# Two-layer transformer trunk with attention and a sixteen-expert mixture

A Trainium2 kernel in Tile, and a series of changes to it. Each change is traced through the code, then its result is given.

Each of the two layers runs an attention part (even or odd), a router, moe, a layer norm and a gated output part. After the first two, weight pieces are loaded in PLAN order by `fetch` on the sync queue, mostly into the 36 [128, 1024] "wt" slots of wp, and `take` hands a piece out, fetching until it is there. In moe seven units of two or four experts pass through gate_up, act, act_T, down and scatter: TensorE multiplies into "w" banks, ScalarE and VectorE split each result of down into a "whi"/"wlo" pair in wsp, and scatter adds it into the four acc banks. A block under `tc.If(rv > 0)` runs `overflow()` after unit 4's gate and up work. Tile derives the semaphores and slot waits from reads and writes, and `tc.issue_after` adds order on one engine.

## The inputs

The reference program's inputs, by name, type and shape:

~~~text
x: float32 [1, 256, 1024]
p: float32 [2, 1, 256, 256]
rel_bias: float32 [32, 4]
router_w: float32 [1024, 16]
even_w_in: float32 [1, 1024, 3072]
even_w_out: float32 [1, 1024, 1024]
even_lambda: float32 [1, 4, 64]
even_diff_norm: float32 [1, 128]
even_ret_norm: float32 [1, 128]
odd_w_in: float32 [1, 1024, 3088]
odd_b_forget: float32 [1, 16]
odd_w_out: float32 [1, 1024, 1024]
ln_mix_g: float32 [2, 1024]
ln_mix_b: float32 [2, 1024]
ln_ffn_g: float32 [2, 1024]
ln_ffn_b: float32 [2, 1024]
moe_w_gate: float32 [2, 16, 1024, 512]
moe_w_up: float32 [2, 16, 1024, 512]
moe_w_down: float32 [2, 16, 512, 1024]
ple_proj: float32 [2, 256, 1024]
ple_gate: float32 [2, 1024, 1024]
~~~

## The kernel

This version passes the check below. Parts that the changes do not touch are left out, as marked.

~~~python
import math
from contextlib import ExitStack
import numpy as np
import concourse.bass as bass
import concourse.tile as tile
from concourse import mybir
from concourse._compat import with_exitstack
F32 = mybir.dt.float32
FR = mybir.dt.float32r
BF = mybir.dt.bfloat16
F16 = mybir.dt.float16
I32 = mybir.dt.int32
U32 = mybir.dt.uint32
AF = mybir.ActivationFunctionType
OP = mybir.AluOpType
AX = mybir.AxisListType
XSLOT = (0, 1, 4), (3, 0, 4)
D = 1024
S = 256
FF = 512
NE = 16
CAP = 64
ALPHA = 4.0 ** 0.25
EPS = 1e-5
UP = 1024.0
LAM_INIT = 0.8 - 0.6 * math.exp(-0.3 * 0)
NEG = -1e30
DEPTH = 2
NBUF = 18
CUT = 2
NSPL = 4
PPAT = 5
FIXED, LIGHT = 6, 32
UNITS = [(0, 1), (2, 3), (4, 5), (6, 7), (8, 9), (12, 13, 14, 15), (10, 11)]
LAST = len(UNITS) - 1
PLACES = {20: "split", 21: "split", **{j + i: n for j in (14, 37, 58) for i, n in enumerate((0, 1, "late"))}, 79: 0, 22: 2}
EARLY = [("pg", DEPTH - 1, 0, 0), ("pg", DEPTH - 1, 0, 1), ("pg", DEPTH - 1, 1, 0)]
def moe_steps(l):
    def down(p, fh=(0, 1)):
        return [("d", l, e, h) for h in fh for e in UNITS[p]]
    out = []
    for p in range(len(UNITS)):
        out += [(n, l, e, kh) for n in ("g", "u") for kh in range(2) for e in UNITS[p]]
        if p:
            out += down(p - 1)
        if p == PPAT:
            out.append(("pp", l, 0))
    for fh in range(2):
        out += down(LAST, (fh,))
        if l == DEPTH - 1 and fh == 0:
            out += EARLY
    out.append(("pp", l, 1))
    i = out.index(("u", l, 2, 1))
    return out[:i] + out[i + 2:i + 8] + out[i:i + 2] + out[i + 8:]
def plan():
    out = []
    for l in range(DEPTH):
        if l == 0:
            cols = [0, 512, 1536, 1024, 2048, 2560]
            out += [("ein", c, kh) for c in cols for kh in range(2)]
        else:
            def qk(g):
                return [("oqk", g, kh) for kh in range(2)]
            def v(h):
                return [("ov", h, kh) for kh in range(2)]
            out += qk(0) + v(0) + qk(1) + v(1) + qk(2) + qk(3)
        out += [("wo", l, kh, nh) for kh in range(2) for nh in range(2)]
        out += moe_steps(l)
        out += [k for k in [("pg", l, nh, kh) for nh in range(2) for kh in range(2)] if k not in EARLY]
    return out
PLAN = plan()
NCHUNK = len(PLAN)
def stored():
    moe = [(n, l, e, h) for l in range(DEPTH) for e in range(NE) for n in "gud" for h in range(2)]
    return moe + [k for k in PLAN if k not in set(moe)]
STORED = stored()
AT = {k: i for i, k in enumerate(STORED)}
PLACE = {}
for _l in range(DEPTH):
    _i = PLAN.index(("g", _l, 0, 0))
    for _j, _p in PLACES.items():
        if (_l, _j) != (DEPTH - 1, 79):
            PLACE[_i + _j] = _p
def piece(inp, key):
    n = key[0]
    def kn(w, k0, c0, nk=4, nc=512):
        return w[k0 * 128:(k0 + nk) * 128, c0:c0 + nc].reshape(nk, 128, nc).transpose(1, 0, 2)
# ... lines 88 to 107 left out
class Blocks:
    def __init__(self, parts):
        self.n = 8 // len(parts)
        self.parts = [t.rearrange("p (k t) -> p k t", k=self.n) for t in parts]
    def __getitem__(self, at):
        p, k, t = at
        i = (k.start if isinstance(k, slice) else k) // self.n
        k = slice(k.start - i * self.n, k.stop - i * self.n) if isinstance(k, slice) else k - i * self.n
        return self.parts[i][p, k, t]
def t5_buckets():
    d = np.maximum(np.arange(256), 1).astype(np.float32)
    large = 16 + (np.log(d / np.float32(16)) / np.float32(math.log(8)) * np.float32(16)).astype(np.int32)
    large = np.minimum(large, 31)
    dist = np.arange(256)
    return np.where(dist < 16, dist, large)
C_ID, C_ONE, C_STR, C_CT, C_ST, C_J, C_STAY = 0, 128, 256, 384, 512, 640, 768
# ... lines 124 to 154 left out
P_MG, P_MB, P_FG, P_FB, P_DG, P_RG, P_BF, P_RW, P_WF, P_END = 0, 16, 32, 48, 64, 65, 66, 67, 323, 579
def params(inp):
    p = np.zeros((128, P_END), np.float32)
    def col(a):
        return a.reshape(2, 8, 128).transpose(2, 0, 1).reshape(128, 16)
# ... lines 160 to 172 left out
def trunk(ctx: ExitStack, tc, w, xT_d, pT_d, prm_d, rows_d, rb_d, cst_d, e_d, dt_d, out):
    nc = tc.nc
    PE, ACT, DVE, POOL = nc.tensor, nc.scalar, nc.vector, nc.gpsimd
    const = ctx.enter_context(tc.tile_pool(name="const", bufs=1))
    big = ctx.enter_context(tc.tile_pool(name="big", bufs=1))
    wp = ctx.enter_context(tc.tile_pool(name="wp", bufs=NBUF * CUT))
    wsp = ctx.enter_context(tc.tile_pool(name="wsp", bufs=NSPL))
    small = ctx.enter_context(tc.tile_pool(name="small", bufs=2))
    psum = ctx.enter_context(tc.tile_pool(name="psum", bufs=4, space=bass.MemoryType.PSUM))
    dram = ctx.enter_context(tc.tile_pool(name="dram", bufs=1, space=bass.MemoryType.DRAM))
    def bank(tag, dt=F32):
        return psum.tile([128, 512], dt, name=tag, tag=tag)
    ahead = {}
    pos = [0]
    def room(n=4):
        return [wp.tile([128, 2048 // CUT], F32, name="wt", tag="wt") for _ in range(n * CUT // 4)]
    def quarters(t):
        return [x[:, j:j + 512] for x in t for j in range(0, x.shape[-1], 512)]
    ranked = {}
    def source(key, c):
        if key[0] in ("g", "u", "d") and key[2] >= FIXED:
            l = key[1]
            of = w[(l * NE + FIXED) * 6:(l + 1) * NE * 6].rearrange("(x j) p c -> x j p c", j=6)
            if callable(ranked[l]):
                ranked[l] = ranked[l]()
            return of[bass.ds(ranked[l][key[2] - FIXED], 1), "gud".index(key[0]) * 2 + key[3], :, c]
        return w[AT[key], :, c]
    def fetch(n=1):
        for _ in range(n):
            i = pos[0]
            if i >= NCHUNK:
                return
            place = PLACE.get(i)
            if place == "split":
                t = [wsp.tile([128, 512], F32, name="wt", tag=g) for g in ("whi", "wlo") for _ in range(2)]
            elif place is None:
                t = room(2 if PLAN[i][0] == "pp" else 4)
            elif place == "late":
                t = [late[0].tile([128, 2048], F32, name="wt", tag="late")]
            else:
                t = [slot(XSLOT[PLAN[i][1]][place], "wt", shape=(128, 2048))]
            c = 0
            for part in t:
                n = part.shape[-1]
                m = 512 if PLAN[i][0] == "d" and PLAN[i][2] in UNITS[LAST] and PLAN[i][3] else n
                for j in range(0, n, m):
                    nc.sync.dma_start(out=part[:, j:j + m], in_=source(PLAN[i], slice(c + j, c + j + m)))
                c += n
            t = quarters(t)
            ahead[PLAN[i]] = t
            pos[0] += 1
    def take(key, drop=True):
        while key not in ahead:
            fetch()
        return ahead.pop(key) if drop else ahead[key]
    late = [None]
    stay = const.tile([128, C_END - C_STAY], F32, name="stay")
    prm = const.tile([128, P_END], F32, name="prm")
    def slot(i, name, dt=F32, shape=(128, 8, S)):
        return big.tile(list(shape), dt, name=name, tag=f"s{i}")
    tmp = slot(2, "tmp", shape=(128, 2048))
    lam_p = tmp[:, 1024:1280]
    em = tmp[0:33, 1280:1664]
    bt = tmp[0:4, 1664:2048]
    cst = tmp[:, 1280:2048]
    rb = const.tile([33, 4], F32, name="rb")
    scr = dram.tile([4, 384], F32, name="scr")
# ... lines 240 to 242 left out
    for i in range(2):
        ahead[PLAN[i]] = quarters(room())
    pos[0] = 2
    for k in range(8):
        if k < 2 or k % 2 == 0:
            k2 = slice(k, k + (2 if k else 1) - k % 2)
            nc.sync.dma_start(out=x0[:, k2, :], in_=xT_d[:, k2, :])
        c = (k % 4) * 512
        nc.sync.dma_start(out=ahead[PLAN[k // 4]][k % 4], in_=w[AT[PLAN[k // 4]], :, c:c + 512])
    nc.sync.dma_start(out=rb, in_=rb_d)
    nc.sync.dma_start(out=em, in_=e_d)
    mhalf = const.tile([128, 8], F32, name="mhalf")
    DVE.memset(mhalf, -0.5)
    warm = const.tile([128, 1], F32, name="warm")
    def preload(after=None):
        with tc.issue_after(after.ins) if after else ExitStack():
            ACT.activation(warm, mhalf[:, 0:1], AF.Exp)
    preload()
    def staying(c, n):
        return stay[:, c - C_STAY:c - C_STAY + n]
# ... lines 263 to 265 left out
    identr = const.tile([128, 128], FR, name="identr")
    ident = identr.bitcast(F32)
    sob = const.tile([128, 256], BF, name="sob")
    onesb, strictb = sob[:, 0:128], sob[:, 128:256]
    rc = const.tile([128, 16], F32, name="rc")
    def centred(l):
        t = wsp.tile([128, 512], F32, name="rt", tag="wlo")
# ... lines 273 to 283 left out
    def rsqrt(out_, in_):
        return POOL.tensor_tensor(out_, in_, mhalf[:, 0:in_.shape[-1]], op=OP.pow)
    def split(hi, lo, src, after=None, eng=None, first=None):
        with tc.issue_after(first.ins) if first else ExitStack():
            i = ACT.activation(hi, src, AF.Copy)
        with tc.issue_after(after.ins) if after else ExitStack():
            return i, (eng or DVE).tensor_tensor(lo, src, hi, op=OP.subtract)
    parted, held = {}, []
    def part(key, j, *how):
        if (key, j) not in parted:
            if held and not how:
                how = held.pop(0)
            parted[key, j] = wsplit(take(key, drop=j == 3)[j], *how)
        return parted[key, j]
    def prepare(keys, n=NSPL):
        for i in range(n):
            part(keys[i // 4], i % 4)
    def early(keys, after):
        for key in keys:
            for j in range(4):
                t = wp.tile([128, 2048 // CUT], FR, name="wf", tag="wt")
                hi, lo = t[:, 0:512], t[:, 512:1024]
                after = split(hi, lo, take(key, drop=j == 3)[j], after[1], None, after[0])
                parted[key, j] = hi, lo
        return after
    def wsplit(src, *how):
        hi = wsp.tile([128, 512], FR, name="whi", tag="whi")
        lo = wsp.tile([128, 512], FR, name="wlo", tag="wlo")
        split(hi, lo, src, *how)
        return hi, lo
    def mm3(o, wa, wb, start, stop):
        for i, (p, q) in enumerate(((0, 0), (1, 0), (0, 1))):
            PE.matmul(o, lhsT=wa[p], rhs=wb[q], start=start and i == 0, stop=stop and i == 2, skip_group_check=True)
    def halves(o):
        return [o[:, 0:256], o[:, 256:512]]
# ... lines 319 to 330 left out
    def proj_tok(banks, keys, x2, then={}):
        for k in range(8):
            w2 = part(keys[k // 4], k % 4)
            for tt in range(2):
                mm3(banks[tt], [t[:, k, tt * 128:(tt + 1) * 128] for t in x2], w2, k == 0, k == 7)
            if k in then:
                then[k]()
    def layer_norm_T(acc, dst, g0, b0, two, n2=None, residual=None, parts=None, copies=None, parting=None):
        st = [small.tile([128, 2, 6], F32, name="lnst") for _ in range(2)]
        pw = []
        m2 = small.tile([128, 2, 2], F32, name="lnmv", bufs=1)
        v2, r2, nm = [small.tile([128, 2], F32, name=n, bufs=1) for n in ("lnve", "lnrs", "lnnm")]
        def bn(tt, nh):
            DVE.bn_stats(st[tt][:, nh, :], acc[tt][nh])
# ... lines 345 to 352 left out
        def shift(tt):
            DVE.tensor_scalar(nm[:, tt:tt + 1], m2[:, tt, 0:1], r2[:, tt:tt + 1], -1.0, op0=OP.mult, op1=OP.mult)
        def scaled(tt, nh, o, eng):
            if eng is ACT:
                return ACT.activation(o, acc[tt][nh], AF.Identity, bias=nm[:, tt:tt + 1], scale=r2[:, tt:tt + 1])
            return DVE.tensor_scalar(o, acc[tt][nh], m2[:, tt, 0:1], r2[:, tt:tt + 1], op0=OP.subtract, op1=OP.mult)
        def own(tt):
            return [two.tile([128, 512], F32, name="tok", tag=("a", "aT", "sT", "sT")[2 * tt + nh], bufs=1 + tt)
                    for nh in range(2)]
        def scale(tt, tok, engs):
            shift(tt)
            for nh in range(2):
                scaled(tt, nh, tok[nh], engs[nh])
            return tok
        def transposed(src, j):
            pt = bank("w").rearrange("p (b t) -> p b t", b=4)
            for b in range(4):
                PE.transpose(pt[:, b, :], src[j][:, b * 128:(b + 1) * 128], ident)
            return pt
# ... lines 372 to 389 left out
            def evac(k, o):
                g, be = prm[:, g0 + k:g0 + k + 1], prm[:, b0 + k:b0 + k + 1]
                if o is ACT:
                    return ACT.activation((dst if k else parts[0])[:, k, :], pts[k], AF.Identity, bias=be, scale=g)
                return DVE.tensor_scalar(dst[:, k, :], pts[k], g, be, op0=OP.mult, op1=OP.add)
            def low(k, o):
                return o.tensor_tensor(parts[1][:, k, :], dst[:, k, :], parts[0][:, k, :], op=OP.subtract)
# ... lines 397 to 435 left out
        z = [two.tile([128, 512], F32, name="tok", tag="sT") for _ in range(2)]
# ... lines 437 to 453 left out
        def upper(tt, tok, nh, after):
            with tc.issue_after(after.ins):
                ACT.activation(n2[0][:, tt, nh * 512:(nh + 1) * 512], tok[nh], AF.Copy)
        def lower(tt, tok, nh, eng):
            c = slice(nh * 512, (nh + 1) * 512)
            return eng.tensor_tensor(n2[1][:, tt, c], tok[nh], n2[0][:, tt, c], op=OP.subtract)
# ... lines 460 to 463 left out
        def finish(after):
            for nh in range(2):
                upper(1, z, nh, after)
            for j in range(2):
                turn(1, z, j, ACT)
            def rest(behind):
                for nh in range(2):
                    with tc.issue_after(behind):
                        i = lower(1, z, nh, DVE)
                return i.ins
            return rest
        return lt, r2[:, 1:2], finish
    def logits_T(w32, xs, tiles=((0, S),)):
# ... lines 477 to 484 left out
        t = wsp.tile([128, 512], F32, name="lgT", tag="whi")[:, 0:256]
        return t, DVE.tensor_copy(t, o[:, 0:256])
    def even(x2, y2, acc):
        with ExitStack() as es:
            one = es.enter_context(tc.tile_pool(name="ev1", bufs=1))
            two = es.enter_context(tc.tile_pool(name="ev2", bufs=2))
            dt = one.tile([128, 4, 256], F32, name="dt")
# ... lines 492 to 519 left out
            def a_scores(h):
                t = two.tile([128, 2, 384], F32, name="t")
# ... lines 522 to 530 left out
                nm = two.tile([128, 2, 2], F32, name="nm")
                DVE.tensor_reduce(nm[:, 1, :], t[:, :, 0:256], axis=AX.X, op=OP.max, negate=True)
                DVE.tensor_reduce(nm[:, 0, :], t[:, :, 256:384], axis=AX.X, op=OP.max, negate=True)
                rs = two.tile([128, 2, 2], F32, name="rs")
# ... lines 535 to 538 left out
                ri = two.tile([128, 2, 2], F32, name="ri", bufs=4)
                DVE.reciprocal(ri, rs)
                co = two.tile([128, 2], F32, name="co")
# ... lines 542 to 553 left out
            def tok(c0, then={}):
                keys = [("ein", c0, kh) for kh in range(2)]
                bk = [bank("acc") for _ in range(2)]
                proj_tok(bk, keys, x2, then)
                return bk
# ... lines 559 to 561 left out
            lsum = one.tile([128, 2], F32, name="lsum")
            lscr = two.tile([128, 2, 384], F32, name="t")[:, 0, 0:64]
# ... lines 564 to 567 left out
            lexp = one.tile([128, 2], F32, name="lexp")
            ACT.activation(lexp, lsum, AF.Exp)
            nlam = one.tile([128, 1], F32, name="nlam")
            DVE.tensor_tensor(nlam, lexp[:, 1:2], lexp[:, 0:1], op=OP.subtract)
            DVE.tensor_scalar(nlam, nlam, LAM_INIT, None, op0=OP.subtract)
            bias = one.tile([128, 4, 384], F32, name="bias")
# ... lines 574 to 613 left out
            sT = one.tile([128, 4, 384], F32, name="sT", tag="bias")
# ... lines 615 to 625 left out
            def pv(src, v, tt, h, o):
                q = slice(h * 128, (h + 1) * 128)
                PE.matmul(o[:, q], lhsT=src[tt], rhs=v[:, 0, q], start=True, stop=tt == 0)
                if tt:
                    PE.matmul(o[:, q], lhsT=src[2], rhs=v[:, 1, q], start=False, stop=True)
            yh, yl = slot(2, "yh", FR), slot(4, "yl", FR)
            y2.extend((yh, yl))
            gs = one.tile([128, 2], F32, name="gs")
# ... lines 634 to 644 left out
            def a_val(tt):
# ... lines 646 to 648 left out
                ms = two.tile([128, 4], F32, name="ms")
                y = two.tile([128, 512], F32, name="ya", tag="t")
                for h in range(4):
                    ACT.activation(y[:, 0:128], o[:, h * 128:(h + 1) * 128], AF.Square, accum_out=ms[:, h:h + 1])
                ra = two.tile([128, 4], F32, name="ra")
                for h in range(4):
                    DVE.tensor_copy(ra[:, h:h + 1], apT[h][1][:, tt, 0:1])
                v = two.tile([128, 4], F32, name="v")
# ... lines 657 to 659 left out
                sc = two.tile([128, 4], F32, name="sc")
# ... lines 661 to 666 left out
            def b_val(tt):
# ... lines 668 to 670 left out
                st = two.tile([128, 4, 6], F32, name="bst")
                mv = two.tile([128, 4, 2], F32, name="bmv")
# ... lines 673 to 676 left out
                v = two.tile([128, 4], F32, name="bv")
                DVE.tensor_scalar(v, mv[:, :, 1], EPS, None, op0=OP.add)
                sc = two.tile([128, 4], F32, name="bsc")
                rsqrt(sc, v)
                y = two.tile([128, 512], F32, name="ya", tag="t")
# ... lines 682 to 686 left out
            ya = [a_val(tt) for tt in range(2)]
            def between(tt):
                to_yT(ya[tt], 0, gs[:, 0:1], tt)
                b_val(tt)
# ... lines 691 to 703 left out
    def whole(x2, *pieces):
        x = Blocks(room())
        for eng, k0, k1 in pieces:
            eng.tensor_tensor(x[:, k0:k1, :], *[t[:, k0:k1, :].bitcast(F32) for t in x2], op=OP.add)
        return x
    def out_proj(l, x, y2, acc, kh, nh, k0=0, k1=4):
        if not acc:
            for tt in range(2):
# ... lines 712 to 725 left out
    def odd(x2, x, y2, acc):
        with ExitStack() as es:
            one = es.enter_context(tc.tile_pool(name="od1", bufs=1))
            two = es.enter_context(tc.tile_pool(name="od2", bufs=2))
            mask = one.tile([128, 256], BF, name="mask")
            POOL.memset(mask[:, 0:128], 0.0)
            DVE.tensor_scalar(mask[:, 128:256], strictb, -NEG, None, op0=OP.mult)
            sel = one.tile([96, 16], BF, name="sel")
# ... lines 734 to 736 left out
            def forget():
# ... lines 738 to 740 left out
                az, mz = [two.tile([128, 384], F32, name="z", tag="p", bufs=4)[0:96, 0:256] for _ in range(2)]
# ... lines 742 to 748 left out
                part = two.tile([128, 384], BF, name="z", tag="p", bufs=4)[0:96, 0:256]
# ... lines 750 to 754 left out
            cum3 = one.tile([96, 256], BF, name="cum3")
# ... lines 756 to 766 left out
            def qk_proj(g, then={}):
# ... lines 768 to 770 left out
                q = two.tile([128, 2, 256], F32, name="qT")
                k = two.tile([128, 2, 256], F32, name="kT")
# ... lines 773 to 775 left out
            def scores(g, b, q, k):
# ... lines 777 to 783 left out
                for i in range(2):
# ... lines 785 to 790 left out
                    nm = two.tile([128, 2], F32, name="nm", bufs=4)
                    p = two.tile([128, 384], F32, name="p", bufs=4)
# ... lines 793 to 795 left out
                    rs = two.tile([128, 2], F32, name="rs", bufs=4)
# ... lines 797 to 799 left out
                    ri = two.tile([128, 2], F32, name="ri", bufs=4)
# ... lines 801 to 830 left out
            def s1(i):
                pr[i] = scores(i // 2, i % 2, *qk[i // 2][:2])
            def t(i):
                turn(pr[i])
            def s2(i):
                values_T(i // 2, i % 2, pr.pop(i))
            def qk_next(g):
                prepare([("oqk", g, kh) for kh in range(2)])
            def v_next(vh):
                prepare([("ov", vh, kh) for kh in range(2)])
            def o_next(kh, nh):
                prepare([("wo", 1, kh, nh)])
            def o(kh, nh, k0, k1):
                out_proj(1, x, y2, acc, kh, nh, k0, k1)
# ... lines 845 to 874 left out
    def router(l, lt, rstd, finish, keep, residual, two):
# ... lines 876 to 879 left out
        def new(shape, name, dt=F32):
            return small.tile([128] + shape, dt, name=name, bufs=1)
# ... lines 882 to 921 left out
        M = keep.tile([128, 2, 16], BF, name="r_M")
# ... lines 923 to 930 left out
        pos = keep.tile([128, 2, 16], F32, name="r_pos")
# ... lines 932 to 935 left out
        NS = NE - FIXED
        tmp = two.tile([128, 512], F32, name="r_tmp", tag="a", bufs=1)
# ... lines 938 to 942 left out
        rank = keep.tile([128, 16], U32, name="r_rank")
        spos = keep.tile([128, 2, 16], F32, name="r_spos")
        def arranged(out, in_):
            DVE.tensor_tensor(prod, perm[:, None].to_broadcast([128, 2, NS, NS]),
                              in_[:, :, None, FIXED:].to_broadcast([128, 2, NS, NS]), op=OP.mult)
            DVE.tensor_reduce(out[:, :, FIXED:], prod, axis=AX.X, op=OP.add)
        def order(behind):
            with tc.issue_after(behind):
                DVE.tensor_copy(load, cnt)
                DVE.scalar_tensor_tensor(key[:, 0, 0:NS], load[:, FIXED:], 16.0, i16[:, 0:NS], op0=OP.mult, op1=OP.subtract)
            DVE.tensor_scalar(key[:, 1, 0:NS], key[:, 0, 0:NS], -1.0, None, op0=OP.mult)
            for i in range(2):
                DVE.max(out=far[:, i, :], in_=key[:, i, 0:NS])
                DVE.max_index(out=rank[:, i * (NS - 4):i * (NS - 4) + 8], in_max=far[:, i, :], in_values=key[:, i, 0:NS])
            ranked[l] = lambda: nc.values_load_multi_w_load_instructions(
                rank[0:1, 0:NS], engines=[mybir.EngineType.SP], min_val=0, max_val=NS - 1,
                skip_runtime_bounds_check_because="indices of the largest of so many")[1]
            DVE.tensor_tensor(perm, i16[:, None, 0:NS].to_broadcast([128, NS, NS]),
                              rank[:, 0:NS, None].to_broadcast([128, NS, NS]), op=OP.is_equal)
            DVE.tensor_copy(spos[:, :, 0:FIXED], pos[:, :, 0:FIXED])
            arranged(spos, pos)
        def later():
# ... lines 965 to 974 left out
            gate = keep.tile([128, 2, 16], F32, name="r_gate")
            DVE.tensor_tensor(gate, eq[:, :, 0, :], eq[:, :, 1, :], op=OP.add)
            sgate = keep.tile([128, 2, 16], F32, name="r_sgate")
# ... lines 978 to 983 left out
            fm = small.tile([1, 16], F32, name="r_fm")
            DVE.tensor_tensor(fm, load[0:1], cap[0:1], op=OP.is_gt)
            fi = keep.tile([1, 1], I32, name="r_fi")
# ... lines 987 to 992 left out
    def moe(l, hT, n2, acc, keep, two, xs, residual, *lt):
# ... lines 994 to 996 left out
            xg, sl, aT, sT, gsl = {}, {}, {}, {}, {}
            last = []
            def gather(q):
                sl[q] = two.tile([128, 2, 8 * CAP], F16, name="sel", tag="a" if q else "aT", bufs=1)[:, :, 0:4 * CAP]
                xg[q] = slot(xs, "xg")
                return select(q, sl[q])
            def together(q):
                us = UNITS[2 * q:2 * q + 2]
                return [us[0] + us[1]] if len(us) == 2 and us[1] == (us[0][-1] + 1, us[0][-1] + 2) else us
            def select(q, sel):
                c = 0
                for es in together(q):
                    n, p = len(es), pos if q == 0 else spos
                    s = LIGHT if es in UNITS and n == 4 else CAP
                    for tt in range(2):
                        i = DVE.tensor_tensor(sel[:, tt, c:c + n * s].rearrange("p (e s) -> p e s", e=n),
# ... lines 1013 to 1015 left out
                return i
            def rows(q, kbs):
                xt, sel = xg[q], sl[q]
                n = 128 * len(UNITS[2 * q:2 * q + 2])
                os = {kb: bank("w").rearrange("p (b s) -> p b s", b=2)[:, :, 0:n] for kb in kbs}
                for tj in ((0, 1, 2), (3,)):
                    for kb, b, i in [(kb, b, i) for kb in kbs for b in range(2) for i in tj]:
                        tt, j, k = i // 2, i % 2, 2 * kb + b
                        PE.matmul(os[kb][:, b, :], lhsT=n2[j][:, tt, k * 128:(k + 1) * 128], rhs=sel[:, tt, 0:n],
                                  start=b == 0 and i == 0, stop=i == 3, skip_group_check=True)
                for kb in kbs:
                    o = os[kb]
                    for b in range(2):
                        k = 2 * kb + b
                        g, be = prm[:, g0 + k:g0 + k + 1], prm[:, b0 + k:b0 + k + 1]
                        if kb % 2:
                            DVE.tensor_scalar(xt[:, k, 0:n], o[:, b, :], g, be, op0=OP.mult, op1=OP.add)
                        else:
                            ACT.activation(xt[:, k, 0:n], o[:, b, :], AF.Identity, bias=be, scale=g)
            def back(q, after=None):
                nonlocal og, sgate, fi
                if q == 0:
                    with tc.issue_after(after):
                        og, sgate, fi = later()
                s32 = two.tile([128, 2, 4 * CAP], F32, name="sel", tag="a", bufs=1)
                select(q, s32)
                o = bank("w").rearrange("p (b t) -> p b t", b=2)
                sg = bank("w")
                us = UNITS[2 * q:2 * q + 2]
                for b in range(len(us)):
                    for tt in range(2):
                        c = slice(b * 128, (b + 1) * 128)
                        PE.transpose(o[:, b, tt * 128:(tt + 1) * 128], s32[:, tt, c], ident)
                        PE.matmul(sg[:, 16 * b:16 * b + 16], lhsT=s32[:, tt, c], rhs=sgate[:, tt, :],
                                  start=tt == 0, stop=tt == 1, skip_group_check=True)
                st = two.tile([128, 2, 256], FR, name="sT")
                DVE.tensor_copy(st[:, 0:len(us)], o[:, 0:len(us)])
                sT[q] = st
                gg = two.tile([128, 2], F32, name="gg")
                if len(together(q)) < len(us):
                    for i in range(2):
                        r, c = slice(64 * i, 64 * i + 64), us[0][i]
                        DVE.tensor_scalar(gg[r], sg[r, c:c + 19:18], 1.0 / ALPHA, None, op0=OP.mult)
                else:
                    for b, es in enumerate(us):
                        n = 128 // len(es)
                        for i, e in enumerate(es):
                            r = slice(n * i, n * i + n)
                            DVE.tensor_scalar(gg[r, b:b + 1], sg[r, 16 * b + e:16 * b + e + 1], 1.0 / ALPHA, None, op0=OP.mult)
                gsl[q] = gg
            def gate_up(p, between, amid=None):
                ps = {}
                for n in ("g", "u"):
                    if n == "u" and between:
                        between()
                    ps[n] = o = bank("w")
                    ws = {}
                    for kh in range(2):
                        for i, e in enumerate(UNITS[p]):
                            ws[i, kh] = take((n, l, e, kh))
                    for k in range(8):
                        if n == "g" and k == 4 and amid:
                            amid()
                        for i in range(len(UNITS[p])):
                            m = 128 // len(UNITS[p])
                            c = (p % 2) * 128 + m * i
                            PE.matmul(o[m * i:m * i + m, :], lhsT=xg[p // 2][:, k, c:c + m],
                                      rhs=ws[i, k // 4][k % 4], start=k == 0, stop=k == 7)
                return ps
            def act(ps):
                a = two.tile([128, FF], F32, name="a", bufs=1)
                ACT.activation(a, ps["g"], AF.Silu)
                DVE.tensor_tensor(a, a, ps["u"], op=OP.mult)
                return a
            def act_T(p, a):
                pt = bank("w")
                for f in range(4):
                    PE.transpose(pt[:, f * 128:(f + 1) * 128], a[:, f * 128:(f + 1) * 128], ident)
                t = two.tile([128, 4, 128], F32, name="aT", bufs=1)
                DVE.tensor_copy(t.rearrange("p f s -> p (f s)"), pt)
                aT[p] = t
            def down(p):
                ws = {}
                for fh in range(2):
                    for i, e in enumerate(UNITS[p]):
                        ws[i, fh] = take(("d", l, e, fh))
                ob = [bank("w") for _ in range(2)]
                steps = [(f, nh, i) for f in range(4) for nh in range(2) for i in range(len(UNITS[p]))]
                m = 128 // len(UNITS[p])
                if p == LAST:
                    steps.sort(key=lambda s: (s[0] // 2, s[2]))
                for f, nh, i in steps:
                            PE.matmul(ob[nh][m * i:m * i + m, :], lhsT=aT[p][:, f, m * i:m * i + m],
                                      rhs=ws[i, f // 2][2 * (f % 2) + nh],
                                      start=f == 0, stop=f == 3)
                y2 = []
                gg = gsl[p // 2][:, p % 2:p % 2 + 1]
                for nh in range(2):
                    yh, yl = [wsp.tile([128, 512], FR, name=n, tag=n) for n in ("whi", "wlo")]
                    with ExitStack() as es:
                        if last:
                            for i in last:
                                es.enter_context(tc.issue_after(i.ins))
                        last[:] = (ACT.activation(yh, ob[nh], AF.Copy, scale=gg),
                                   DVE.scalar_tensor_tensor(yl, ob[nh], gg, yh, op0=OP.mult, op1=OP.subtract))
                    y2.append((yh, yl))
                return y2
            def scatter(p, y2):
                for nh in range(2):
                    for tt in range(2):
                        for i in range(2):
                            j = PE.matmul(acc[tt][nh], lhsT=sT[p // 2][:, p % 2, tt * 128:(tt + 1) * 128],
                                          rhs=y2[nh][i], start=False,
                                          stop=p == LAST and i == 1, skip_group_check=True)
                return j
            def overflow():
                T = two.tile
# ... lines 1133 to 1135 left out
                for j in range(4):
                    o = bank("w").rearrange("p (b t) -> p b t", b=2)
                    hT.append(wsp.tile([128, 2, S], F32, name="ohT", tag="wlo"))
                    for b in range(2):
# ... lines 1140 to 1144 left out
                        ACT.activation(hT[j][:, b, :], o[:, b, :], AF.Identity, bias=prm[:, b0 + k:b0 + k + 1],
                                       scale=prm[:, g0 + k:g0 + k + 1])
                pieces = w[0:DEPTH * NE * 6].rearrange("(x j) p (k c) -> x j p k c", j=6, k=4)
                downs = w.rearrange("x p (r c) -> x p r c", r=4)
                with tc.For_i(0, 4 * NE) as it:
                    e, f = [nc.s_assert_within(v, 0, m, skip_runtime_bounds_check_because="of 64 steps, four to an expert")
                            for v, m in ((it >> 2, NE - 1), (it & 3, 3))]
                    gu = {}
                    for j in range(4):
                        gu[j] = wsp.tile([128, 4, 128], F32, name="ow", tag="whi")
# ... lines 1155 to 1162 left out
                    for i in range(2):
                        for k in range(8):
                            PE.matmul(o[:, i * S:(i + 1) * S], lhsT=gu[2 * i + k // 4][:, k % 4, :], rhs=hT[k // 2][:, k % 2, :],
                                      start=i == 0 and k == 0, stop=k == 7, skip_group_check=True)
                    at = T([128, S], F32, name="oa", tag="a", bufs=1)
                    ACT.activation(at, o[:, 0:S], AF.Silu)
                    DVE.tensor_tensor(at, at, o[:, S:2 * S], op=OP.mult)
                    DVE.tensor_tensor(at, at, ob[:, 0:S], op=OP.mult)
                    for nh in range(2):
                        wt = wsp.tile([128, 512], F32, name="ow", tag="whi")
# ... lines 1173 to 1176 left out
            def pp(half, pT, ppT):
                wpp = take(("pp", l, half))
                out = []
                if l == DEPTH - 1:
                    for tt in range(2):
                        pb = bank("w")
                        for k in range(2):
                            PE.matmul(pb, lhsT=pT[:, k, tt * 128:(tt + 1) * 128], rhs=wpp[k], start=k == 0, stop=k == 1)
                        out.append((ppT.rearrange("p (t h q) s -> p t h (q s)", t=2, h=2)[:, tt, half, :], pb))
                    return out
                for kb in (2 * half, 2 * half + 1):
                    pb = bank("w").rearrange("p (b t) -> p b t", b=2)
                    for b in range(2):
                        for k in range(2):
                            c = (2 * kb + b) % 4 * 128
                            PE.matmul(pb[:, b, :], lhsT=wpp[k][:, c:c + 128], rhs=pT[:, k, :],
                                      start=k == 0, stop=k == 1, skip_group_check=True)
                    out.append((ppT[:, 2 * kb:2 * kb + 2, :], pb))
                return out
            def broadcast():
                gb = slot(XSLOT[l][0], "gb", shape=(128, 2, 2, 512))
                for j, p in enumerate((P_FG, P_FB)):
                    for nh in range(2):
# ... lines 1200 to 1204 left out
                return gb
            gb = None
            chosen = gather(0)
            behind = rest(chosen.ins)
            rows(0, (0, 1))
            order(behind)
            for p in range(len(UNITS)):
                ps = gate_up(p, (lambda: act_T(0, a)) if p == 1 else
                             None if p % 2 else lambda: back(p // 2, chosen.ins),
                             None if p else lambda: rows(0, (2, 3)))
                a = act(ps)
                if p:
                    y2 = down(p - 1)
                    act_T(p, a)
                    scatter(p - 1, y2)
                if p == LAST and l == DEPTH - 1:
                    last[:] = early(EARLY, last)
                if p % 2 and p < LAST:
                    gather(p // 2 + 1)
                    rows(p // 2 + 1, (0, 1))
                    rows(p // 2 + 1, (2, 3))
                if p == 4:
                    fetch(11)
                    rv = nc.values_load(fi, min_val=0, max_val=1)
                    with tc.If(rv > 0):
                        overflow()
                if p == 5 and l + 1 < DEPTH:
                    centred(l + 1)
                if p == 5 and l == DEPTH - 1:
                    gb = broadcast()
                if p == PPAT:
                    pT = slot(XSLOT[l][1], "pT", shape=(128, 2, S))
                    nc.gpsimd.dma_start(out=pT, in_=pT_d[l])
                    ppT = keep.tile([128, 8, S], F32, name="ppT", tag="late")
                    for o in pp(0, pT, ppT):
                        DVE.tensor_scalar(*o, 0.5, None, op0=OP.mult)
            with tc.issue_after(scatter(LAST, down(LAST)).ins):
                return ppT, pp(1, pT, ppT), gb
    def ple(l, h2T, h22, ppT):
        x2 = slot(3, "xh", FR), slot(0, "xl", FR)
        x0 = Blocks(room())
        def gates(nh):
            keys = [("pg", l, nh, kh) for kh in range(2)]
            gb = [bank("acc") for _ in range(2)]
            proj_T([o for t in gb for o in halves(t)], keys, h22, 4)
            return gb
        def mix(g, nh, b):
            blk = slice(4 * nh + b, 4 * nh + b + 2)
            x = x0[:, blk, :]
            ACT.activation(x, g.rearrange("p (b t) -> p b t", b=2), AF.Tanh, scale=0.5)
            DVE.scalar_tensor_tensor(x, x, 1.0, ppT[:, blk, :], op0=OP.add, op1=OP.mult)
            DVE.tensor_tensor(x, x, h2T[:, blk, :], op=OP.add)
            split(*[t[:, blk, :] for t in x2], x)
        for nh, key in ((0, ("pg", l, 1, 0)), (1, ("oqk", 0, 0))):
            gb = gates(nh)
            prepare([key])
            for i, g in enumerate(gb):
                mix(g, nh, 2 * i)
        return x2, x0
    def ple_out(l, toks, after, h22, pp, gb):
        fetch(4)
        h, xs = [[t for _ in range(2) for t in room(2)] for _ in range(2)]
        pp = pp.rearrange("p (t h q) s -> p t h (q s)", t=2, h=2)
        def at(ts, tt, nh):
            c = 2 * tt + nh
            m = ts[0].shape[-1] // 512
            return ts[c // m][:, c % m * 512:(c % m + 1) * 512]
        for nh in range(2):
            for tt in range(2):
                o = at(h, tt, nh)
                with tc.issue_after(after.ins):
                    POOL.tensor_tensor(o, toks[tt][nh], gb[:, 0, nh, :], op=OP.mult)
                POOL.tensor_tensor(o, o, gb[:, 1, nh, :], op=OP.add)
        def mix(g, tt, nh, c, eng=DVE):
            x = at(xs, tt, nh)[:, c]
            ACT.activation(x, g, AF.Tanh, scale=0.5)
            DVE.scalar_tensor_tensor(x, x, 1.0, pp[:, tt, nh, c], op0=OP.add, op1=OP.mult)
            eng.tensor_tensor(x, x, at(h, tt, nh)[:, c], op=OP.add)
            nc.sync.dma_start(out=out[tt * 128:(tt + 1) * 128, 512 * nh + c.start:512 * nh + c.stop], in_=x)
        quarter = [slice(0, 256), slice(256, 512)]
        units = [[(tt, slice(0, 512)) for tt in range(2)], [(tt, c) for tt in range(2) for c in quarter]]
        for nh in range(2):
            keys = [("pg", l, nh, kh) for kh in range(2)]
            gs = [bank("w" if i > 1 else "acc")[:, 0:u[1].stop - u[1].start] for i, u in enumerate(units[nh])]
            ws = {}
            for k in range(8):
                ws[k] = part(keys[k // 4], k % 4)
                steps = [(k, tt, i, j) for tt in range(2) for i in range(3) for j, u in enumerate(units[nh])
                         if u[0] == tt] if k < 5 else \
                    [(kk, u[0], i, j) for j, u in enumerate(units[nh]) for kk in range(5, 8) for i in range(3)] \
                    if k == 7 else []
                for kk, tt, i, j in steps:
                    PE.matmul(gs[j], lhsT=h22[i % 2][:, kk, tt * 128:(tt + 1) * 128], rhs=ws[kk][i // 2][:, units[nh][j][1]],
                              start=kk == 0 and i == 0, stop=kk == 7 and i == 2, skip_group_check=True)
            if nh == 0:
                prepare([("pg", l, 1, 0)])
            for i, (g, u) in enumerate(zip(gs, units[nh])):
                mix(g, u[0], nh, u[1], POOL if nh and i < 2 else DVE)
    x2 = slot(0, "xh", FR), slot(1, "xl", FR)
    for k0, k1 in ((0, 1), (1, 2), (2, 4), (4, 6), (6, 8)):
        split(*[t[:, k0:k1, :] for t in (*x2, x0)])
    for l in range(DEPTH):
        acc, y2 = [], []
        (even if l == 0 else odd)(*((x2,) if l == 0 else (x2, x0)), y2, acc)
        with ExitStack() as es:
            keep = es.enter_context(tc.tile_pool(name=f"mk{l}", bufs=1))
            two = es.enter_context(tc.tile_pool(name=f"mo{l}", bufs=2))
# ... lines 1312 to 1317 left out
            def residual(i0, i1):
                for i in range(i0, i1):
                    tt, k = i // 8, i % 8
                    if len(z2) == tt:
                        z2.append([bank("acc") for _ in range(2)])
                    PE.matmul(z2[tt][k // 4][:, (k % 4) * 128:(k % 4 + 1) * 128],
                              lhsT=hT[:, k, tt * 128:(tt + 1) * 128], rhs=ident, start=k % 4 == 0, stop=False,
                              skip_group_check=True)
# ... lines 1326 to 1330 left out
            toks = layer_norm_T(acc, h2T, P_FG + 8 * l, P_FB + 8 * l, two, parts=h22, copies=copies,
                         parting=lambda j, *how: part(("pg", l, 0, 0), j, *how))
            if l < DEPTH - 1:
                x2, x0 = ple(l, h2T, h22, ppT)
            else:
                ple_out(l, *toks, h22, ppT, gb)
def kernel(**inputs):
# ... lines 1338 to 1341 left out
    arrays = {
        "in_w_dram": np.stack([piece(inp, k) for k in STORED]),
        "in_xT_dram": inp["x"][0].T.reshape(8, 128, S).transpose(1, 0, 2),
        "in_pT_dram": inp["p"][:, 0].transpose(0, 2, 1).reshape(DEPTH, 2, 128, S).transpose(0, 2, 1, 3),
        "in_prm_dram": params(inp),
        "in_rows_dram": inp["even_lambda"][0].reshape(-1),
# ... lines 1348 to 1354 left out
    args = [nc.dram_tensor(k, v.shape, mybir.dt.from_np(v.dtype), kind="ExternalInput").ap() for k, v in arrays.items()]
    args.append(nc.dram_tensor("out_0_dram", (S, D), F32, kind="ExternalOutput").ap())
# ... lines 1357 to 1361 left out
~~~

## The check

Each version is built for the chip and then run in the instruction-level simulator with its race detector on. The run must end, and the outputs must be finite and agree with the reference within bounds. A version can fail by a data race (a PSUM bank conflict among them), a semaphore race, a deadlock, NaN or inf, wrong values, a read of memory that it has not written, or a refusal by the build. The simulator fills memory that was never written with NaN and refuses most reads of bytes that still belong to an earlier tile. Tile gives a tile its slot at its first write; tiles of one tag take their slots in the order in which the code first writes them, while other ready work may be reordered; a deadlock over slots is found when the kernel is built.

## Change 1, to the kernel above

~~~diff
--- before.py
+++ after.py
@@ -45,11 +45,15 @@
             out += down(p - 1)
         if p == PPAT:
             out.append(("pp", l, 0))
-    for fh in range(2):
-        out += down(LAST, (fh,))
-        if l == DEPTH - 1 and fh == 0:
-            out += EARLY
+    out += down(LAST, (0,))
+    if l == DEPTH - 1:
+        out += EARLY[:1]
+    out += down(LAST, (1,))
+    if l == DEPTH - 1:
+        out += EARLY[1:2]
     out.append(("pp", l, 1))
+    if l == DEPTH - 1:
+        out += EARLY[2:]
     i = out.index(("u", l, 2, 1))
     return out[:i] + out[i + 2:i + 8] + out[i:i + 2] + out[i + 8:]
 def plan():
~~~

The change reorders PLAN in the last layer so that the three EARLY pieces are fetched one after each half of down(LAST) and one after the second pp piece, instead of together between the halves. Two things are to be checked: whether the "wt" slots of wp can hold all that early(EARLY, last) fetches and writes before down(LAST) is issued, and whether PLAN still lists every piece exactly once.

When `early(EARLY, last)` runs, gate_up(6) and down(5) have taken every piece up to offset 92 from ("g", 1, 0, 0). `take` now brings in the two half-0 down pieces, EARLY[0], the two half-1 pieces, EARLY[1], the pp piece and EARLY[2]. `room()` gives two tiles per piece, pp takes one, and each `wf` tile is one. The down pieces make 8 tiles, raw EARLY 6, pp 1 and `wf` 12, which is 27 of NBUF * CUT = 36 even if no raw tile returns. The older moe pieces are read by matmuls traced earlier, which wait on none of these. Every first write gets its slot.

`EARLY[:1]`, `EARLY[1:2]` and `EARLY[2:]` cover the list without overlap, and each half of down(LAST) is added once. plan() then appends only the "pg" keys not in EARLY, here ("pg", 1, 1, 1). The reordering starts after offset 64 + 28 + 1 + 2 = 95, past the largest PLACES offset of 79, so no placement moves. `ahead` is looked up by key, so pieces that arrive early are found.

Verdict: it passes the check.

Result: the version passed the check.

## Change 2, to the kernel above

~~~diff
--- before.py
+++ after.py
@@ -1063,7 +1063,7 @@
                             r = slice(n * i, n * i + n)
                             DVE.tensor_scalar(gg[r, b:b + 1], sg[r, 16 * b + e:16 * b + e + 1], 1.0 / ALPHA, None, op0=OP.mult)
                 gsl[q] = gg
-            def gate_up(p, between, amid=None):
+            def gate_up(p, between, amid=None, soon=None):
                 ps = {}
                 for n in ("g", "u"):
                     if n == "u" and between:
@@ -1076,6 +1076,8 @@
                     for k in range(8):
                         if n == "g" and k == 4 and amid:
                             amid()
+                        if n == "g" and k == 2 and soon:
+                            soon()
                         for i in range(len(UNITS[p])):
                             m = 128 // len(UNITS[p])
                             c = (p % 2) * 128 + m * i
@@ -1208,15 +1210,16 @@
             behind = rest(chosen.ins)
             rows(0, (0, 1))
             order(behind)
+            y2 = {}
             for p in range(len(UNITS)):
                 ps = gate_up(p, (lambda: act_T(0, a)) if p == 1 else
                              None if p % 2 else lambda: back(p // 2, chosen.ins),
-                             None if p else lambda: rows(0, (2, 3)))
+                             None if p else lambda: rows(0, (2, 3)),
+                             (lambda: scatter(p - 2, y2.pop(p - 2))) if p - 2 in y2 else None)
                 a = act(ps)
                 if p:
-                    y2 = down(p - 1)
+                    y2[p - 1] = down(p - 1)
                     act_T(p, a)
-                    scatter(p - 1, y2)
                 if p == LAST and l == DEPTH - 1:
                     last[:] = early(EARLY, last)
                 if p % 2 and p < LAST:
@@ -1224,6 +1227,7 @@
                     rows(p // 2 + 1, (0, 1))
                     rows(p // 2 + 1, (2, 3))
                 if p == 4:
+                    scatter(3, y2.pop(3))
                     fetch(11)
                     rv = nc.values_load(fi, min_val=0, max_val=1)
                     with tc.If(rv > 0):
@@ -1238,7 +1242,9 @@
                     ppT = keep.tile([128, 8, S], F32, name="ppT", tag="late")
                     for o in pp(0, pT, ppT):
                         DVE.tensor_scalar(*o, 0.5, None, op0=OP.mult)
-            with tc.issue_after(scatter(LAST, down(LAST)).ins):
+            y2[LAST] = down(LAST)
+            scatter(LAST - 1, y2[LAST - 1])
+            with tc.issue_after(scatter(LAST, y2[LAST]).ins):
                 return ppT, pp(1, pT, ppT), gb
     def ple(l, h2T, h22, ppT):
         x2 = slot(3, "xh", FR), slot(0, "xl", FR)
~~~

The change delays most units' scatters, keeping the results of down in a dictionary until a later gate_up, the p == 4 branch or the end of moe. Two things are to be checked: whether the "whi" and "wlo" slots of wsp suffice for every y2 pair held at once, and whether each scatter runs exactly once while its sT tile still owns its slot.

Each call of down writes two "whi" and two "wlo" tiles, and wsp has NSPL = 4 slots per tag. `soon` in gate_up(p) scatters unit p - 2 before down(p - 1) is called, so for p = 2, 3, 4 and 6 no earlier unit is pending when the next is written. At p == 4 unit 3 is scattered before the `tc.If`, so overflow's four "wlo" tiles `ohT` and four "whi" tiles `gu` find no pair pending. At the end `y2[5]` and `y2[6]` are both held: 2 + 2 of 4 in each tag. early, which runs between them, uses wp. The two pieces that `fetch` places as "split" are read in gate_up(1), before down(0) writes its pairs. At p == 5 of layer 0 the `rt` tile of `centred` takes one "wlo" slot beside the two of `y2[4]`. The slots suffice.

Units 0, 1 and 2 go through `soon` at p = 2, 3 and 4, and unit 3 is popped at p == 4. At p = 5, `p - 2 in y2` is false. Unit 4 goes at p = 6, units 5 and 6 after the loop: once each. Tag "sT" has two slots. sT[2], written in gate_up(4), follows scatter(1) in gate_up(3). sT[3], written in gate_up(6), follows scatter(3). sT[2] and sT[3] stay until the last two scatters have read them.

Verdict: it passes the check.

Result: the version passed the check.

## Change 3, on top of change 2

~~~diff
--- before.py
+++ after.py
@@ -1227,7 +1227,6 @@
                     rows(p // 2 + 1, (0, 1))
                     rows(p // 2 + 1, (2, 3))
                 if p == 4:
-                    scatter(3, y2.pop(3))
                     fetch(11)
                     rv = nc.values_load(fi, min_val=0, max_val=1)
                     with tc.If(rv > 0):
~~~

The change removes the scatter of unit 3 at p == 4, so that the soon callback of the next gate_up issues it after the overflow block. Two things are to be checked: whether overflow can get its "whi" and "wlo" slots of wsp while y2[3] is pending, and whether sT[1] keeps its slot until scatter(3) has read it.

At p == 4, down(3) writes two "whi" and two "wlo" tiles of wsp, which has NSPL = 4 slots per tag, and `y2[3]` holds them unread. The block under `tc.If(rv > 0)` comes next. Its body makes four `ohT` tiles with tag "wlo", and every trip of the loop reads all four through `rhs=hT[k // 2]`. As a discrete unit the block needs four free "wlo" slots, whatever rv is, and it finds two. The four `gu` tiles are short of "whi" in the same way, but stand later in the body.

The other two "wlo" slots return only after scatter(3). `soon` now calls it in gate_up(5), after the block. overflow returns nothing, so its contribution has to be added into the acc banks, in lines left out, and scatter(3) writes the same banks and is ordered after it. The block waits for scatter(3), and scatter(3) stands behind the block: the circle is closed.

sT[2] in back(2) reuses sT[0]'s slot, and sT[3] is written only in gate_up(6). So sT[1] keeps its slot, but scatter(3) never gets to read it.

Verdict: it deadlocks.

Result: the version deadlocked.

~~~text
DeadlockException: Deadlock detected!
Tile pT_2680 (needed by I-2681, InstDMACopy from kernel.py::1240) is waiting for a slot of tag 's1' of pool 'big' (bufs=1); all of that tag's slots are held by wt_2330.
Tile ohT_2376 (needed by I-2372, BassTileConditionalBlock from kernel.py::1232) is waiting for a slot of tag 'wlo' of pool 'wsp' (bufs=4); only 2 of that tag's slots are held (by wlo_2306, wlo_2310), but this control-flow block can't start until as many are free as its body uses.
[cut]
~~~

## Change 4, to the kernel above

~~~diff
--- before.py
+++ after.py
@@ -1218,7 +1218,7 @@
                     act_T(p, a)
                     scatter(p - 1, y2)
                 if p == LAST and l == DEPTH - 1:
-                    last[:] = early(EARLY, last)
+                    last[:] = early(EARLY[:1], last)
                 if p % 2 and p < LAST:
                     gather(p // 2 + 1)
                     rows(p // 2 + 1, (0, 1))
@@ -1238,7 +1238,8 @@
                     ppT = keep.tile([128, 8, S], F32, name="ppT", tag="late")
                     for o in pp(0, pT, ppT):
                         DVE.tensor_scalar(*o, 0.5, None, op0=OP.mult)
-            with tc.issue_after(scatter(LAST, down(LAST)).ins):
+            y2 = down(LAST)
+            with tc.issue_after(scatter(LAST, y2).ins):
                 return ppT, pp(1, pT, ppT), gb
     def ple(l, h2T, h22, ppT):
         x2 = slot(3, "xh", FR), slot(0, "xl", FR)
~~~

The change passes only EARLY[:1] to early, leaving the other two pieces to part in ple_out, and names the result of down(LAST) before scattering it. Two things are to be checked: whether the wsp "whi" and "wlo" slots free up in time for the pieces now split through part, and whether the "wt" slots suffice while the unsplit EARLY[1:] tiles stay in ahead.

ple_out takes ("pg", 1, 0, 0) from `parted`, where early left it in `wf` tiles, for k 0 to 3. For k 4 to 7 of nh 0, part splits ("pg", 1, 0, 1) into four "whi" and four "wlo" tiles, the NSPL = 4 of each tag. The pairs of down(LAST) that held two of them were read by `scatter(LAST, y2)`, traced earlier. Matmuls at k 4 and k 7 read all four. Only then does `prepare([("pg", l, 1, 0)])` write four more. In nh 1 the steps for k 0 to 3 each read one of these before part writes ("pg", 1, 1, 1) for k 4 to 7. Each new tile follows the readers of the tile it replaces, so the slots free up.

In PLAN EARLY[1:] precedes the half-1 down pieces, so down(LAST) fetches both, 4 "wt" tiles that stay in `ahead`. With 8 tiles for the four down pieces, 2 raw and 4 `wf` for EARLY[0], 1 for pp, 2 for ("pg", 1, 1, 1) and 4 for `h` and `xs`, the sum is 25 of 36. The name y2 alters no order, since down(LAST) is still evaluated before scatter.

Verdict: it passes the check.

Result: the version passed the check.

## Change 5, to the kernel above

~~~diff
--- before.py
+++ after.py
@@ -1103,7 +1103,7 @@
                 steps = [(f, nh, i) for f in range(4) for nh in range(2) for i in range(len(UNITS[p]))]
                 m = 128 // len(UNITS[p])
                 if p == LAST:
-                    steps.sort(key=lambda s: (s[0] // 2, s[2]))
+                    steps.sort(key=lambda s: (s[0] // 2, s[0] // 2 * s[1], s[0], s[1]))
                 for f, nh, i in steps:
                             PE.matmul(ob[nh][m * i:m * i + m, :], lhsT=aT[p][:, f, m * i:m * i + m],
                                       rhs=ws[i, f // 2][2 * (f % 2) + nh],
~~~

The change reorders the last unit's down matmuls, interleaving its experts and, in the second half of f, finishing nh 0 before nh 1. Two things are to be checked: whether every region of ob[nh] still sees its f == 0 matmul first and its f == 3 matmul last, and whether a start on one expert's partitions leaves the other expert's partial sums in that bank intact.

For UNITS[LAST] the list holds f 0 to 3, nh 0 and 1, and i 0 and 1. The new key puts f 0 and 1 first, each with nh 0 then 1. For f 2 and 3, `s[0] // 2 * s[1]` equals nh, so the order is f 2 and 3 for nh 0, then f 2 and 3 for nh 1. The sort is stable, so i 0 precedes i 1 at each (f, nh). Every pair (nh, i) therefore sees f as 0, 1, 2, 3, with `start=f == 0` on its first matmul and `stop=f == 3` on its last. The operands `ws[i, f // 2]` were all taken before the loop.

The two nh have separate "w" banks. With m = 64, expert 0 writes partitions 0 to 63 and expert 1 writes 64 to 127. The PSUM page of the Trainium skill states that such a start clears written-bits over one bank and only the 32-partition quadrants that the matmul writes. Expert 1's start clears quadrants 2 and 3, while expert 0's sum sits in quadrants 0 and 1. Both sums survive the interleaving.

Verdict: it passes the check.

Result: the version passed the check.
